# A change to a kernel

A Trainium2 kernel in Tile for eight cores. Each change is traced through the code before it is run; then its result is given, and at the end why.

## The inputs

From the reference program:

~~~python
D_MODEL = 2048
BATCH = 1
SEQ = 256
DEPTH = 1
N_HEADS = 8
HEAD_DIM = 128
V_HEAD_DIM = 2 * HEAD_DIM
QK_WIDTH = N_HEADS * 2 * HEAD_DIM
ATTN_WIDTH = N_HEADS * V_HEAD_DIM
ROPE_THETA = 10000.0
Q_BLOCK = 128
SUBLN_EPS = 1e-5
LAMBDA_STD = 0.1
CONV_CH = D_MODEL
CONV_WIDTH = 31
LN_EPS = 1e-5
D_FF = 4 * D_MODEL
NORM_EPS = 1e-6
NEG_INF = -1e30
IN_WIDTH = 2 * QK_WIDTH + ATTN_WIDTH + 2 * CONV_CH + 2 * D_MODEL
SPLITS = (QK_WIDTH, 2 * QK_WIDTH, 2 * QK_WIDTH + ATTN_WIDTH,
          2 * QK_WIDTH + ATTN_WIDTH + 2 * CONV_CH,
          2 * QK_WIDTH + ATTN_WIDTH + 2 * CONV_CH + D_MODEL)
kernel_name = 'hybrid_diffattn_conformer_gated'
_first_inputs = setup_float32
_narrow_inputs = setup_float32
~~~

The reference program's inputs, by name, type and shape, before any split over the cores:

~~~text
x: bfloat16 [1, 256, 2048]
pre_mix_gain: bfloat16 [1, 2048]
w_in: bfloat16 [1, 2048, 14336]
lambda_q1: bfloat16 [1, 128]
lambda_k1: bfloat16 [1, 128]
lambda_q2: bfloat16 [1, 128]
lambda_k2: bfloat16 [1, 128]
subln_gain: bfloat16 [1, 256]
glu_bias: bfloat16 [1, 4096]
dw_kernel: bfloat16 [1, 31, 2048]
dw_bias: bfloat16 [1, 2048]
conv_ln_gain: bfloat16 [1, 2048]
conv_ln_bias: bfloat16 [1, 2048]
w_conv_out: bfloat16 [1, 2048, 2048]
b_conv_out: bfloat16 [1, 2048]
w_out: bfloat16 [1, 2048, 2048]
post_mix_gain: bfloat16 [1, 2048]
pre_ff_gain: bfloat16 [1, 2048]
w_ff1: bfloat16 [1, 2048, 8192]
w_ff2: bfloat16 [1, 8192, 2048]
post_ff_gain: bfloat16 [1, 2048]
~~~

## The kernel

This version passes the check below. Parts that the changes do not touch are left out, as marked.

~~~python
import contextlib
import numpy as np
import ml_dtypes
import concourse.bass as bass
from concourse import mybir
ALL = ("core_a", "core_b", "hbm")
F32 = mybir.dt.float32
F32R = mybir.dt.float32r
BF = mybir.dt.bfloat16
AF = mybir.ActivationFunctionType
OP = mybir.AluOpType
AX = mybir.AxisListType
GROUPS = [list(range(8))]
def input_shard_spec():
    return {
        "conv_ln_gain": (None, ALL),
        "conv_ln_bias": (None, ALL),
        "b_conv_out": (None, ALL),
        "dw_kernel": (None, None, ALL),
        "dw_bias": (None, ALL),
        "w_conv_out": (None, None, ALL),
        "w_out": (None, None, ALL),
        "w_ff1": (None, None, ALL),
        "w_ff2": (None, ALL, None),
    }
def kernel(tc, ins, outs):
    nc = tc.nc
    V, S, T, G = nc.vector, nc.scalar, nc.tensor, nc.gpsimd
# ... lines 29 to 39 left out
    with contextlib.ExitStack() as st:
        cst = st.enter_context(tc.sbuf_pool(name="cst", bufs=1))
# ... lines 42 to 45 left out
        psB = st.enter_context(tc.psum_pool(name="psB", bufs=4))
        st.enter_context(tc.manual_schedule(engines={mybir.EngineType.PE, mybir.EngineType.SP}))
        SLOT = {"xr": 0, "w_cv": 1, "w_cg": 2, "w_q": 3, "dia0": 4, "dia1": 5, "w_k": 6, "w_v": 7, "w_ga": 8, "w_gc": 9,
# ... lines 49 to 52 left out
        def w8(name, cols=4096):
            return ring.tile([128, cols], BF, name=name, offset=int(SLOT[name] * 8192))
        sent, hold = [], []
        def load(out, in_, depth=None, small=False):
            depth = depth or (6 if len(sent) < 16 else 4)
            i = nc.sync.dma_start(out=out, in_=in_)
            if not small and len(sent) >= depth:
                tc.add_manual_dep(i.ins, sent[-depth].ins.name,
                                  mybir.DependencyInfo(mybir.DependencyClass.Sync, mybir.DependencyReason.DATA),
                                  reason="bounded load queue")
            while hold:
                tc.add_manual_dep(i.ins, hold.pop().ins.name,
# ... lines 65 to 68 left out
        ident = cst.tile([128, 128], BF, name="ident")
        ident = ident[:]
        wtile = cst.tile([128, 128], BF, name="wtile")
        V.memset(wtile[:], 1.0)
        G.affine_select(ident, wtile[:], pattern=[[1, 128]], compare_op=OP.is_equal, fill=0.0, base=0, channel_multiplier=-1)
        vrowA = cst.tile([16, 2, 128], BF, name="vrowA")
# ... lines 75 to 80 left out
        wdw = cst.tile([8, 4, 256], BF, name="wdw")
# ... lines 82 to 84 left out
        def in_piece(nm, t, i, step):
            v = t[:].rearrange("p (c n) -> p c n", c=16)
            load(out=v[:, i * step:(i + 1) * step, :],
                              in_=wsrc[:, i * step:(i + 1) * step, bass.ds(pid * 256 + widx[nm] * 2048, 256)])
            return v
        def load_in(nm, pieces=4):
            t = w8("w_" + nm)
            for i in range(pieces):
                v = in_piece(nm, t, i, 16 // pieces)
            return v
        def load_x(i):
            load(out=xr[:, :, 512 * i:512 * i + 512], in_=xsrc[:, :, 512 * i:512 * i + 512])
# ... lines 97 to 108 left out
        vrowB = cst.tile([32, 128], BF, name="vrowB")
        pidg = G.partition_id()
        def own(nm, row, off=0):
            G.dma_start(out=vrowB[row:row + 2, :], in_=ins[nm][0, bass.ds(pidg * 256 + off, 256)].rearrange("(c p) -> c p", p=128))
# ... lines 113 to 119 left out
        rp = cst.tile([128, 512], F32, name="rp")
# ... lines 121 to 124 left out
        negm = cst.tile([128, 128], BF, name="negm")
# ... lines 126 to 128 left out
        lamr = cst.tile([1, 4, 128], BF, name="lamr")
# ... lines 130 to 136 left out
        w["gc"] = wgc[:].rearrange("p (c n) -> p c n", c=16)
        def load_w(nm, src, cols, pieces=4):
            t = w8(nm)
            n = 4096 // cols
            v = t[:].rearrange("p (c n) -> p c n", n=cols)
            s = max(1, n // pieces)
            cp = 1024 if n < pieces else cols
            for i in range(0, n, s):
                for c0 in range(0, cols, cp):
                    load(out=v[:, i:i + s, c0:c0 + cp], in_=src[:, i:i + s, c0:c0 + cp])
            return v
# ... lines 148 to 154 left out
        blk32 = cst.tile([128, 128], F32, name="blk32")
        permT = cst.tile([128, 135], BF, name="permT")
        xrow = cst.tile([128, 2, 256], BF, name="xrow")
        gpostB = cst.tile([128, 256], BF, name="gpostB")
        gpfB = cst.tile([128, 256], BF, name="gpfB")
        def piece(dst, src):
            return lambda: load(out=dst, in_=src)
        def ff1_piece(i, j):
            def go():
                if j == 0:
                    ff1.append(w8(f"ff1_{i}")[:].rearrange("p (c n) -> p c n", n=1024))
                load(out=ff1[i][:, j:j + 1, :], in_=ff1s[:, 4 * i + j:4 * i + j + 1, :])
            return go
        def ff2_piece(i, c):
            def go():
                if c == 0:
                    ff2.append(w8(f"ff2_{i}")[:].rearrange("p (c n) -> p c n", n=512))
                load(out=ff2[i][:, c:c + 2, :], in_=ff2s[:, c:c + 2, 512 * i:512 * i + 512])
            return go
        def tabs():
            load(out=blk32[:], in_=tab_blk[:], small=True)
            load(out=permT[:], in_=tab_perm[:], small=True)
            for h in range(2):
                load(out=xrow[:, h, :], in_=ins["x"][0, bass.ds(pid * 16 + 128 * h, 16), :].rearrange("r (g c) -> (r g) c", c=256), small=True)
            load(out=gpostB[:], in_=ins["post_mix_gain"][0].rearrange("(o g c) -> o g c", o=1, c=256).broadcast_to([16, 8, 256]), small=True)
            load(out=gpfB[:], in_=ins["post_ff_gain"][0].rearrange("(o g c) -> o g c", o=1, c=256).broadcast_to([16, 8, 256]), small=True)
        todo = [lambda i=i: in_piece("ga", wga, i, 4) for i in range(2, 4)]
        todo += [lambda i=i: in_piece("gc", wgc, i, 4) for i in range(4)]
        todo += [piece(wco[:, i:i + 4, :], wcos[:, i:i + 4, :]) for i in range(0, 16, 4)]
        todo += [piece(wout[:, i:i + 4, :], wouts[:, i:i + 4, :]) for i in range(0, 16, 4)]
        todo += [ff1_piece(i, j) for i in range(4) for j in range(4)]
        todo += [ff2_piece(0, c) for c in range(0, 8, 2)] + [tabs]
        todo += [ff2_piece(i, c) for i in range(1, 4) for c in range(0, 8, 2)]
        def pump(n, gate=None):
            if gate is not None:
                hold.append(gate)
            for _ in range(min(n, len(todo))):
                todo.pop(0)()
        eye32 = cst.tile([128, 128], F32, name="eye32")
        V.tensor_copy(eye32[:], ident)
        eye32 = eye32[:]
        ones32 = cst.tile([128, 128], F32, name="ones32")
        G.memset(ones32[:], 1.0)
        onesr = cst.tile([128, 128], F32R, name="onesr")
        G.tensor_copy(onesr[:], ones32[:])
        onesr = onesr[:]
        eps6 = cst.tile([128, 1], F32, name="eps6")
        G.memset(eps6[:], 1e-6)
        onec = cst.tile([128, 1], BF, name="onec")
        V.memset(onec[:], 1.0 / 2048)
        onec = onec[:]
        half = cst.tile([128, 8], F32, name="nhalf")
        V.memset(half[:], -0.5)
        cpad = cst.tile([128, 2, 287], BF, name="cpad")
        V.memset(cpad[:, :, 0:31], 0.0)
        id4 = cst.tile([128, 32], BF, name="id4")
        with nc.allow_low_precision("sum of one 1 and three 0"):
            V.tensor_reduce(id4[:], ident.rearrange("p (c m) -> p m c", c=4), AX.X, OP.add)
        def rsqrt(out, in_, n):
            return G.tensor_tensor(out, in_, half[:, 0:n], OP.pow)
        def rsqrt_act(out, in_, **kw):
            S.activation(out, in_, AF.Abs_reciprocal_sqrt, **kw)
        def diag(cols):
            dg = wk.tile([128, 2, 128], F32R, name="dg", tag="dg", bufs=2)
            for i, c in enumerate(cols):
                if isinstance(c, tuple):
                    V.tensor_scalar(dg[:, i, :], eye32, c[0], c[1], OP.mult, OP.mult)
                else:
                    last = V.tensor_scalar(dg[:, i, :], eye32, c, None, OP.mult)
                    if len(last_copy) == 2:
                        last_copy.append(last)
            return dg[:, 0:len(cols), :]
        def bcast(dst_ps, dg):
            T.matmul(dst_ps, lhsT=onesr, rhs=dg, start=True, stop=True)
        def warm(n):
            wp = psB.tile([128, 512], F32, name="wp", tag="pb")
            for i in range(n):
                T.matmul(wp[:].rearrange("p (a b) -> p a b", b=128), lhsT=wtile[:], rhs=wtile[:].rearrange("p (o b) -> p o b", o=1).broadcast_to([128, 4, 128]), start=True, stop=True)
        warm(5)
        xss = cst.tile([128, 2, 4], F32, name="xss")
        junk = cst.tile([128, 512], BF, name="junk")
        uT = cst.tile([128, 16, 256], BF, name="uT")
        xg2 = cst.tile([128, 16, 256], BF, name="xg2")
        gA = cst.tile([128, 32], F32, name="gA")
        g_pre, g_ff = gA[:, 0:16], gA[:, 16:32]
        pts = []
        def xpose(q, mid=None):
            n = 2
            pt = psB.tile([128, 4, 256], BF, name="pt", tag="pb")
            for c in range(4):
                if c == 2 and mid:
                    mid()
                for t in range(2):
                    T.transpose(pt[:, c, 128 * t:128 * t + 128], xr[:, t, 512 * q + 128 * c:512 * q + 128 * c + 128], ident)
            for c in range(0, 4, n):
                V.tensor_tensor(uT[:, 4 * q + c:4 * q + c + n, :], pt[:, c:c + n, :],
                                g_pre[:, 4 * q + c:4 * q + c + n].rearrange("p (c o) -> p c o", o=1).broadcast_to([128, n, 256]), OP.mult)
            pts.append(pt)
        last_copy = [None]
        def xcopy(q):
            for c in range(4):
                last_copy[0] = S.activation(xg2[:, 4 * q + c, :], pts[q][:, c, :], AF.Copy, scale=g_ff[:, 4 * q + c:4 * q + c + 1])
        def xsq(q):
            for t in range(2):
                S.activation(junk[:], xr[:, t, 512 * q:512 * q + 512], AF.Square, accum_out=xss[:, t, q:q + 1])
        def u_(c):
            return uT[:, c, :]
        def proj(wv, act, name, lo=0, hi=256, mid=None):
            p = psA.tile([128, 2, 256], F32, name=name, tag="pa")
            for c in range(16):
                if mid and c in mid:
                    mid[c]()
                for t in range(2):
                    T.matmul(p[:, t, lo:hi], lhsT=wv[:, c, 128 * t:128 * t + 128], rhs=act(c),
                             start=(c == 0 and t == 0), stop=(c == 15), skip_group_check=True)
            return p
        def gains(i):
            pgA = psB.tile([128, 16], BF, name="pgA", tag="pb")
            T.transpose(pgA[:], vrowA[:, i, :], ident[0:16, 0:16])
            (S.copy if i else V.tensor_copy)(gA[:, 16 * i:16 * i + 16], pgA[:])
        act_order = contextlib.ExitStack()
        act_order.enter_context(tc.manual_schedule(engines={mybir.EngineType.Activation, mybir.EngineType.DVE}))
        xpose(0, lambda: gains(0))
        xsq(0)
        dw4 = cst.tile([128, 8, 8], BF, name="dw4")
# ... lines 280 to 286 left out
        def taps():
            pd = psA.tile([128, 8, 8], F32, name="pd", tag="pa")
            for b in range(8):
                for q in range(4):
                    T.matmul(pd[32 * q:32 * q + 32, b, :], lhsT=wdw[:, q, 32 * b:32 * b + 32], rhs=ident[0:8, 0:8], start=True, stop=True, skip_group_check=True)
            pds.append(pd)
        def dw4_copy():
            V.tensor_scalar(dw4[:], pds[0][:], 0.5, None, OP.mult)
        def mid8():
            taps()
            xpose(3)
            dw4_copy()
            xsq(3)
            xcopy(1)
            xcopy(2)
            xcopy(3)
            act_order.close()
        def mid4():
            xpose(2)
            xsq(2)
        pcv = proj(w["cv"], u_, "pcv", mid={3: mid4, 8: mid8})
        vT_ = cst.tile([128, 18], F32, name="vT_")
        cc = cst.tile([128, 10], F32, name="ccols")
# ... lines 310 to 312 left out
        rB = cst.tile([128, 256], F32, name="rB")
        cosr, sinr = cosb, sinb
        rstdc = cst.tile([128, 2], F32, name="rstdc")
        def cg4():
            pgB = psB.tile([128, 32], BF, name="pgB", tag="pb")
            T.transpose(pgB[:, 0:18], vrowB[0:18, :], ident[0:18, 0:18])
            V.tensor_copy(vT_[:], pgB[:, 0:18])
            V.tensor_scalar(cc[:, 0:2], vT_[:, 2:4], 0.5, None, OP.mult)
            V.tensor_scalar(cc[:, 2:6], vT_[:, 4:8], 0.5, None, OP.mult)
            V.tensor_scalar(cc[:, 6:8], vT_[:, 12:14], 0.4, None, OP.mult)
            V.tensor_tensor(cc[:, 8:10], vT_[:, 14:16], vT_[:, 16:18], OP.mult)
        def cg12():
            rstd = cst.tile([128, 2, 2], F32, name="rstd")
            G.tensor_tensor(rstd[:], xss[:, :, 0:2], xss[:, :, 2:4], OP.add)
            G.tensor_tensor(rstd[:, :, 0], rstd[:, :, 0], rstd[:, :, 1], OP.add)
            G.tensor_scalar(rstd[:, :, 1], rstd[:, :, 0], 1.0 / 2048, 1e-6, OP.mult, OP.add)
            last_copy.append(rsqrt(rstdc[:], rstd[:, :, 1], 2))
            dgs["u"] = diag([rstdc[:, t:t + 1] for t in range(2)])
        dgs = {}
        def cg14():
            pr = psB.tile([128, 256], F32, name="pr", tag="pb")
            bcast(pr[:].rearrange("p (t s) -> p t s", t=2), dgs["u"])
            V.tensor_copy(rB[:], pr[:])
        pcg = proj(w["cg"], u_, "pcg", mid={0: cg12, 7: cg4, 10: cg14})
        b_val, b_co, dwb = vT_[:, 0:2], vT_[:, 8:10], vT_[:, 10:12]
        hb_gate, hln_g, hln_b, sub4, ggo = cc[:, 0:2], cc[:, 2:4], cc[:, 4:6], cc[:, 6:8], cc[:, 8:10]
        def two(ap, n=256):
            return ap.rearrange("p (o s) -> p o s", o=1).broadcast_to([128, 2, n])
        for b in range(4, 8):
            with tc.issue_after(last_copy[1].ins):
                G.tensor_tensor(W4[:, b], id4[:].rearrange("p (o m) -> p o m", o=1).broadcast_to([128, 8, 32]),
                                dw4[:, b, :].rearrange("p (g o) -> p g o", o=1).broadcast_to([128, 8, 32]), OP.mult)
        zv = wk.tile([128, 2, 256], F32, name="zv", tag="zz")
        zg = wk.tile([128, 2, 256], F32, name="zg", tag="zz")
        zgi = V.tensor_tensor(zg[:], pcg[:], two(rB[:]), OP.mult)
        with tc.issue_after(zgi.ins):
            V.tensor_tensor(zv[:], pcv[:], two(rB[:]), OP.mult)
        for t in range(2):
            V.tensor_scalar(zv[:, t, :], zv[:, t, :], b_val[:, t:t + 1], None, OP.add)
        sg = wk.tile([128, 2, 256], F32, name="sg", tag="sg")
        for t in range(2):
            S.activation(sg[:, t, :], zg[:, t, :], AF.Tanh, scale=0.5, bias=hb_gate[:, t:t + 1])
        for t in range(2):
            cpi = V.scalar_tensor_tensor(cpad[:, t, 31:287], sg[:, t, :], 1.0, zv[:, t, :], OP.add, OP.mult)
        def rope(p, o, name, lo, hi):
            n = hi - lo
            a = wk.tile([128, 2, 256], F32, name=name + "a", tag="zz")
            b = wk.tile([128, 2, 256], F32, name=name + "b", tag="zz2")
            V.tensor_tensor(a[:, :, 0:n], p[:, :, lo:hi], two(cosr[:, lo:hi], n), OP.mult)
            for i, j in [(0, 64), (64, 0)]:
                V.tensor_tensor(b[i:i + 64, :, 0:n], p[j:j + 64, :, lo:hi],
                                sinr[i:i + 64, lo:hi].rearrange("p (o s) -> p o s", o=1).broadcast_to([64, 2, n]), OP.mult)
            V.tensor_tensor(o[:, :, lo:hi], a[:, :, 0:n], b[:, :, 0:n], OP.add)
        spi = []
        def spread():
            x4 = X4.rearrange("p (t c) n -> p t c n", t=2)
            for i in range(16):
                q, c = i % 4, i // 4
                e = "VSGVVVSVGVVSVGVV"[i]
                o, z = x4[32 * q:32 * q + 32, :, c, :], cpad[32 * c:32 * c + 32, :, 28 + q:284 + q]
                if e == "S":
                    S.activation(o, z, AF.Copy)
                elif e == "G":
                    G.tensor_copy(o, z)
                else:
                    spi.append(V.tensor_copy(o, z))
        qT = cst.tile([128, 2, 256], BF, name="qT")
        kT = cst.tile([128, 2, 256], BF, name="kT")
        spread()
        with tc.issue_after(spi[-1].ins):
            V.tensor_tensor(rp[0:64].rearrange("p (i s) -> p i s", i=2), rp[0:64].rearrange("p (i s) -> p i s", i=2),
                            rB[0:64].rearrange("p (o s) -> p o s", o=1).broadcast_to([64, 2, 256]), OP.mult)
            V.tensor_copy(rp[64:128], rp[0:64])
            V.tensor_scalar(rp[0:64, 256:512], rp[0:64, 256:512], -1.0, None, OP.mult)
        pq = proj(w["q"], u_, "pq")
        lam = cst.tile([1, 8], F32, name="lam")
        lj = cst.tile([1, 2, 128], F32, name="lj")
        with tc.issue_after(spi[-1].ins):
            for i in range(2):
                V.tensor_tensor(lj[:, i, :], lamr[:, 2 * i, :], lamr[:, 2 * i + 1, :], OP.mult)
        V.reduce_sum(lam[:, 0:2], lj[:], axis=AX.X)
        S.activation(lam[:, 2:4], lam[:, 0:2], AF.Exp)
        V.tensor_tensor(lam[:, 4:5], lam[:, 3:4], lam[:, 2:3], OP.subtract)
        V.tensor_scalar(lam[:, 4:5], lam[:, 4:5], -0.2, None, OP.add)
        lamc = cst.tile([128, 1], F32, name="lamc")
        neglam = lamc[:]
        def lam_all():
            plam = psB.tile([128, 1], F32, name="plam", tag="pb")
            T.matmul(plam[:], lhsT=ones32[0:1, :], rhs=lam[0:1, 4:5], start=True, stop=True)
            V.tensor_copy(lamc[:], plam[:])
        rope(pq, qT, "q", 0, 256)
        scl = float(128 ** -0.5)
        aT = cst.tile([128, 384], BF, name="aT")
        ma = cst.tile([128, 2, 256], F32, name="ma")
        P = cst.tile([128, 2, 256], F32, name="P")
        gate = {"ga": cst.tile([128, 2, 256], F32, name="gga"), "gc": cst.tile([128, 2, 256], F32, name="ggc")}
        att = {}
        def scores(b):
            nk = 128 * (b + 1)
            ps = psB.tile([128, 2, 256], F32, name="ps", tag="pb")
            for m in range(2):
                T.matmul(ps[:, m, 0:nk], lhsT=qT[:, m, 128 * b:128 * b + 128], rhs=kT[:, m, 0:nk], start=(m == 0), stop=False, skip_group_check=True)
                T.matmul(ps[:, m, nk - 128:nk], lhsT=ident, rhs=negm, start=False, stop=True, skip_group_check=True)
            att["s%d" % b] = ps
        def maxes(b):
            nk = 128 * (b + 1)
            ps = att["s%d" % b]
            mx = wk.tile([128, 2], F32, name="mx", tag="mx")
            V.reduce_max(mx[:], ps[:, :, 0:nk], axis=AX.X)
            V.tensor_scalar(mx[:], mx[:], -scl, None, OP.mult)
            att["s%d" % b] = ps, mx
        def exps(b):
            nk = 128 * (b + 1)
            ps, mx = att["s%d" % b]
            p = wk.tile([128, 2, 256], F32, name="p", tag="p")
            l = wk.tile([128, 2], F32, name="l", tag="l")
            for m in range(2):
                S.activation(p[:, m, 0:nk], ps[:, m, 0:nk], AF.Exp, scale=scl, bias=mx[:, m:m + 1], accum_out=l[:, m:m + 1])
            att["s%d" % b] = p, l
        def softmax(b):
            nk = 128 * (b + 1)
            p, l = att["s%d" % b]
            r = wk.tile([128, 2], F32, name="r", tag="r")
            V.reciprocal(r[:], l[:])
            V.tensor_tensor(r[:, 1:2], r[:, 1:2], neglam, OP.mult)
            att["s%d" % b] = p, r
        def softmax_b(b):
            nk = 128 * (b + 1)
            p, r = att["s%d" % b]
            a = wk.tile([128, 256], BF, name="a", tag="a")
            V.tensor_scalar(p[:, 1, 0:nk], p[:, 1, 0:nk], r[:, 1:2], None, OP.mult)
            V.scalar_tensor_tensor(a[:, 0:nk], p[:, 0, 0:nk], r[:, 0:1], p[:, 1, 0:nk], OP.mult, OP.add)
            att[b] = a
        def atrans(b):
            nk = 128 * (b + 1)
            pat = psB.tile([128, 256], BF, name="pat", tag="pb")
            for kb in range(b + 1):
                T.transpose(pat[:, 128 * kb:128 * kb + 128], att[b][:, 128 * kb:128 * kb + 128], ident)
            S.activation(aT[:, 128 * b:128 * b + nk], pat[:, 0:nk], AF.Copy)
        def aout(b):
            po = psB.tile([128, 256], F32, name="po", tag="pb")
            for kb in range(b + 1):
                T.matmul(po[:], lhsT=aT[:, 128 * b + 128 * kb:128 * b + 128 * kb + 128], rhs=vS[:, kb, :], start=(kb == 0), stop=(kb == b))
            oss = wk.tile([128, 2], F32, name="oss", tag="oss")
            S.activation(junk[:, 0:256], po[:], AF.Square, accum_out=oss[:, 0:1])
            G.tensor_scalar(oss[:, 0:1], oss[:, 0:1], 1.0 / 256, 1e-5, OP.mult, OP.add)
            rsqrt(oss[:, 1:2], oss[:, 0:1], 1)
            att["o%d" % b] = po, oss
        def aout_b(b):
            po, oss = att["o%d" % b]
            on = wk.tile([128, 256], BF, name="on", tag="on")
            S.activation(on[:], po[:], AF.Copy, scale=oss[:, 1:2])
            att["o%d" % b] = on
        def otrans(b):
            pot = psB.tile([128, 2, 128], BF, name="pot", tag="pb")
            on = att["o%d" % b]
            for t in range(2):
                T.transpose(pot[:, t, :], on[:, 128 * t:128 * t + 128], ident)
            lo, hi = 128 * b, 128 * b + 128
            V.tensor_tensor(ma[:, :, lo:hi], gate["ga"][:, :, lo:hi], pot[:], OP.mult)
        st.enter_context(tc.manual_schedule(engines={mybir.EngineType.DVE, mybir.EngineType.Activation}))
        cr = cst.tile([128, 2, 256], BF, name="cr")
        csq = cst.tile([128, 2, 256], BF, name="csq")
        ldg = {}
        def conv():
            for t in range(2):
                pc = psB.tile([128, 256], F32, name="pc", tag="pb")
                for g in range(7, -1, -1):
                    z = 28 - 4 * g
                    for c in range(4):
                        T.matmul(pc[32 * c:32 * c + 32, z:], lhsT=W4[:, 4 * t + c, g, :], rhs=X4[:, 4 * t + c, 0:256 - z],
                                 start=(g == 7), stop=(g == 0), skip_group_check=True)
                S.activation(cr[:, t, :], pc[:], AF.Identity, bias=dwb[:, t:t + 1])
                S.activation(csq[:, t, :], pc[:], AF.Square, bias=dwb[:, t:t + 1])
        lall = xch.tile([128, 8, 4], F32, name="lall")
        def ln_stats():
            pst = psB.tile([128, 4], F32, name="pst", tag="pb")
            for h in range(2):
                for s_, src in enumerate([cr, csq]):
                    for t in range(2):
                        T.matmul(pst[:, 2 * s_ + h:2 * s_ + h + 1], lhsT=src[:, t, 128 * h:128 * h + 128], rhs=onec, start=(t == 0), stop=(t == 1))
            lst = cst.tile([128, 4], F32, name="lst")
            gate_i = S.copy(lst[:], pst[:])
            with tc.collective(replica_groups=GROUPS, shared_outs=[lall[:]], sems=1, stream="ln") as col:
                n = col.remote_dma_broadcast_einops(lall[:], lst[:], remote_sem=col.sems[0], repeat="R p f -> S p R f")
                col.wait_inc(col.sems[0], n, acquire=[lall[:]])
            return gate_i
        lnv = cst.tile([128, 12], F32, name="lnv")
        def ln_var():
            V.tensor_reduce(lnv[:, 0:4], lall[:].rearrange("p r f -> p f r"), AX.X, OP.add)
            V.tensor_tensor(lnv[:, 4:6], lnv[:, 0:2], lnv[:, 0:2], OP.mult)
            V.tensor_tensor(lnv[:, 6:8], lnv[:, 2:4], lnv[:, 4:6], OP.subtract)
            V.tensor_scalar(lnv[:, 8:10], lnv[:, 6:8], 0.0, 1e-5, OP.max, OP.add)
            rsqrt(lnv[:, 10:12], lnv[:, 8:10], 2)
        def ln_diag(h):
            r = lnv[:, 10 + h:11 + h]
            ldg[h] = diag([r, (r, lnv[:, h:h + 1])])
        cs = cst.tile([128, 2, 2, 128], BF, name="cs")
        call = {}
        def ln_bcast(h):
            plr = psB.tile([128, 2, 128], F32, name="plr", tag="pb")
            bcast(plr[:], ldg[h])
            return plr
        def ln_norm(h, plr):
            rs = slice(128 * h, 128 * h + 128)
            cn = wk.tile([128, 2, 128], F32, name="cn", tag="zz")
            V.tensor_tensor(cn[:], cr[:, :, rs], plr[:, 0:1, :].broadcast_to([128, 2, 128]), OP.mult)
            V.tensor_tensor(cn[:], cn[:], plr[:, 1:2, :].broadcast_to([128, 2, 128]), OP.subtract)
            return cn
        def ln_tanh(h, cn):
            cth = wk.tile([128, 2, 128], F32, name="cth", tag="sg")
            for t in range(2):
                S.activation(cth[:, t, :], cn[:, t, :], AF.Tanh, scale=hln_g[:, t:t + 1], bias=hln_b[:, t:t + 1])
            return cth
        lnch = {}
        def ln_ch(h, cn):
            ch = wk.tile([128, 2, 128], F32, name="ch", tag="zz2")
            for t in range(2):
                if h:
                    S.activation(ch[:, t, :], cn[:, t, :], AF.Identity, scale=hln_g[:, t:t + 1], bias=hln_b[:, t:t + 1])
                else:
                    V.tensor_scalar(ch[:, t, :], cn[:, t, :], hln_g[:, t:t + 1], hln_b[:, t:t + 1], OP.mult, OP.add)
            lnch[h] = ch
        def ln_silu(h, cn, cth, mid=None):
            ch = lnch[h]
            if mid:
                mid()
            i = V.scalar_tensor_tensor(cs[:, h], cth[:], 1.0, ch[:], OP.add, OP.mult)
            call[h] = gather("call" + "AB"[h], cs[:, h], "c%d" % h)
            return i
        def gather(nm, src, stream):
            dst = w8(nm, 2048)[:].rearrange("p (r t c) -> p r t c", t=2, r=8)
            with tc.collective(replica_groups=GROUPS, shared_outs=[dst], sems=1, stream=stream) as col:
                n = col.remote_dma_broadcast_einops(dst, src, remote_sem=col.sems[0], repeat="R p t f -> S p R t f")
                col.wait_inc(col.sems[0], n, acquire=[dst])
            return dst
        def gate_evict(nm, p, lo, hi, base=0):
            z = wk.tile([128, 2, 256], F32, name="z" + nm, tag="zz")
            V.tensor_tensor(z[:, :, lo:hi], p[:, :, lo - base:hi - base], two(rB[:, lo:hi], hi - lo), OP.mult)
            S.activation(gate[nm][:, :, lo:hi], z[:, :, lo:hi], AF.Tanh, scale=0.5)
        def u_half(h):
            return lambda c: uT[:, c, 128 * h:128 * h + 128]
        def cat(tl):
            return lambda c: tl[:, c // 2, c % 2, :]
        def ga_evict(h, p):
            gate_evict("ga", p, 128 * h, 128 * h + 128, 128 * h)
        def ga_scale(h):
            lo, hi = 128 * h, 128 * h + 128
            for t in range(2):
                S.activation(gate["ga"][:, t, lo:hi], gate["ga"][:, t, lo:hi], AF.Identity, scale=sub4[:, t:t + 1], bias=sub4[:, t:t + 1])
        def gc_evict(h, p):
            gate_evict("gc", p, 128 * h, 128 * h + 128, 128 * h)
        def gc_scale(h):
            lo, hi = 128 * h, 128 * h + 128
            S.activation(P[:, :, lo:hi], gate["gc"][:, :, lo:hi], AF.Copy, scale=0.5, bias=0.5)
        mT = cst.tile([128, 2, 2, 128], BF, name="mT")
        mall = {}
        def conv_out(h, mid=None):
            lo, hi = 128 * h, 128 * h + 128
            pco = proj(wco, cat(call[h]), "pco", 0, 128, mid=mid)
            mc = wk.tile([128, 2, 128], F32, name="mc", tag="zz2")
            for t in range(2):
                V.scalar_tensor_tensor(mc[:, t, :], pco[:, t, 0:128], b_co[:, t:t + 1], P[:, t, lo:hi], OP.add, OP.mult)
            i = V.tensor_tensor(mT[:, h], mc[:], ma[:, :, lo:hi], OP.add)
            mall[h] = gather("mall" + "AB"[h], mT[:, h], "m%d" % h)
            return i
        yT = cst.tile([128, 2, 2, 128], BF, name="yT")
        yg = cst.tile([128, 2, 2, 128], BF, name="yg")
        ysall, yall, ydg = {}, {}, {}
        ysq_ = {}
        def w_out(h, mid=None, after=None):
            py = proj(wout, cat(mall[h]), "py", 0, 128, mid=mid)
            ysq = wk.tile([128, 2, 128], BF, name="ysq", tag="ysq")
            S.activation(ysq[:], py[:, :, 0:128], AF.Square)
            if after:
                after()
            for t in range(2):
                V.tensor_scalar(yg[:, h, t, :], py[:, t, 0:128], ggo[:, t:t + 1], None, OP.mult)
            S.activation(yT[:, h], py[:, :, 0:128], AF.Copy)
            ysq_[h] = ysq
        def w_stat(h):
            ysq = ysq_[h]
            pys = psB.tile([128, 1], F32, name="pys", tag="pb")
            for t in range(2):
                T.matmul(pys[:], lhsT=ysq[:, t, :], rhs=onec, start=(t == 0), stop=(t == 1))
            yst = wk.tile([128, 1], F32, name="yst", tag="yst")
            i = V.tensor_copy(yst[:], pys[:])
            dst = w8("yall" + "AB"[h], 2048)[:].rearrange("p (r t c) -> p r t c", t=2, r=8)
            ysall[h] = xch.tile([128, 8, 1], F32, name="ysall%d" % h)
            with tc.collective(replica_groups=GROUPS, shared_outs=[dst, ysall[h][:]], sems=2, stream="y%d" % h) as col:
                n2 = col.remote_dma_broadcast_einops(ysall[h][:], yst[:], remote_sem=col.sems[1], repeat="R p f -> S p R f")
                n = col.remote_dma_broadcast_einops(dst, yg[:, h], remote_sem=col.sems[0], repeat="R p t f -> S p R t f")
                col.wait_inc(col.sems[1], n2, acquire=[ysall[h][:]])
                col.wait_inc(col.sems[0], n, acquire=[dst])
            yall[h] = dst
            return i
        def y_sum(h):
            ysum = wk.tile([128, 2], F32, name="ysum", tag="ysum")
            V.tensor_reduce(ysum[:, 0:1], ysall[h][:].rearrange("p r f -> p f r"), AX.X, OP.add)
            if h:
                rsqrt_act(ysum[:, 1:2], ysum[:, 0:1], bias=eps6[:])
            else:
                V.tensor_scalar(ysum[:, 0:1], ysum[:, 0:1], 1e-6, None, OP.add)
                rsqrt(ysum[:, 1:2], ysum[:, 0:1], 1)
            ydg[h] = ysum
        def y_diag(h):
            ydg[h] = diag([ydg[h][:, 1:2]])
        def y_bcast(h):
            pa_ = psB.tile([128, 128], F32, name="pa_", tag="pb")
            bcast(pa_[:].rearrange("p (o s) -> p o s", o=1), ydg[h])
            return pa_
        def ff_in(h, pa_, groups=[(0, 1), (1, 1), (2, 2), (4, 2), (6, 2)]):
            lo, hi = 128 * h, 128 * h + 128
            for r0, n in groups:
                tt = wk.tile([128, 4, 128], BF, name="tt", tag="tt", bufs=2)
                V.tensor_tensor(tt[:, 0:2 * n, :], yall[h][:, r0:r0 + n].rearrange("p r t c -> p (r t) c"),
                                pa_[:].rearrange("p (o s) -> p o s", o=1).broadcast_to([128, 2 * n, 128]), OP.mult)
                xs = xg2[:, 2 * r0:2 * r0 + 2 * n, lo:hi]
                V.tensor_tensor(xs, tt[:, 0:2 * n, :], xs, OP.add)
        fT = cst.tile([128, 8, 256], BF, name="fT")
        def ff1_evict(h, i, pf):
            lo, hi = 128 * h, 128 * h + 128
            for k in range(0, 4, 2):
                rl = wk.tile([128, 2, 128], F32, name="rl", tag="rl", bufs=2)
                S.activation(rl[:], pf[:, k:k + 2, :], AF.Relu)
                V.tensor_tensor(fT[:, 4 * i + k:4 * i + k + 2, lo:hi], rl[:], rl[:], OP.mult)
        pfs = {}
        def ff1_half(h, mid, blocks):
            lo, hi = 128 * h, 128 * h + 128
            pf = [psA.tile([128, 4, 128], F32, name=f"pf{i}", tag="pa") for i in range(2)]
            pfs[h] = pf
            for i, cr_ in blocks:
                for c in cr_:
                    if (i, c) in mid:
                        mid[(i, c)]()
                    for j in (range(8) if i is None else range(4 * i, 4 * i + 4)):
                        T.matmul(pf[j // 4][:, j % 4, :], lhsT=ff1[c // 4][:, c % 4, 128 * j:128 * j + 128], rhs=xg2[:, c, lo:hi],
                                 start=(c == 0 and j % 4 == 0), stop=(c == 15), skip_group_check=True)
                if i is not None:
                    ff1_evict(h, i, pf[i])
        hs = cst.tile([128, 10], F32, name="hs")
        hrow = cst.tile([128, 2, 256], F32, name="hrow")
        rsq = cst.tile([128, 4], F32, name="rsq")
        def squares(src, k):
            for rt in range(2):
                S.activation(junk[:, 0:256], src[:, rt, :], AF.Square, accum_out=rsq[:, k + rt:k + rt + 1])
        def rowsum(k):
            pp = psB.tile([128, 2], F32, name="ppr", tag="pb")
            T.matmul(pp[:], lhsT=blk32[:], rhs=rsq[:, k:k + 2], start=True, stop=True)
            return pp
        def hrow_a():
            pp = rowsum(0)
            rsqrt_act(hs[:, 2:4], pp[:], scale=1.0 / 2048, bias=eps6[:])
            for rt in range(2):
                V.scalar_tensor_tensor(hrow[:, rt, :], yrow[:, rt, :], hs[:, 2 + rt:3 + rt], gpostB[:], OP.mult, OP.mult)
            V.tensor_tensor(hrow[:], hrow[:], xrow[:], OP.add)
        def hrow_b():
            pp = rowsum(2)
            V.tensor_scalar(hs[:, 4:6], pp[:], 1.0 / 2048, 1e-6, OP.mult, OP.add)
            V.scalar_tensor_tensor(hs[:, 8:10], hs[:, 4:6], 1e-6, hs[:, 4:6], OP.mult, OP.mult)
        fin = cst.tile([128, 2, 256], BF, name="fin")
        outv = outs[0][0].rearrange("(t s r) (g c) -> t (r g) s c", t=2, s=8, r=16, c=256)
        frA = cst.tile([128, 256], BF, name="frA")
        def sum_rows(i, src, groups):
            with tc.collective(replica_groups=GROUPS, shared_outs=[frA[:]], shared_ins=[src], sems=1, stream="s%d" % i) as col:
                n = 0
                for k, g in enumerate(groups):
                    n += col.remote_dma_broadcast_einops(frA[g::8], src[:, 256 * k:256 * k + 256], remote_sem=col.sems[0], reduce="R (S p) c -> S p c", op=OP.add)
                col.wait_inc(col.sems[0], n, acquire=[frA[:]])
        def ff2_first(mid={}):
            fp = w8("fp0", 2048)
            pq = {}
            for n4, js in [(0, range(4)), (1, range(4)), (0, range(4, 8)), (1, range(4, 8)), (2, range(8)), (3, range(8))]:
                if js[0] == 0:
                    pq[n4] = psA.tile([128, 512], F32, name="pff2", tag="pa")
                for j in js:
                    if (n4, j) in mid:
                        mid[(n4, j)]()
                    T.matmul(pq[n4][:], lhsT=fT[:, j, 0:128], rhs=ff2[n4][:, j, :], start=(j == 0), stop=(j == 7))
                if js[-1] == 7:
                    S.activation(fp[:, 512 * n4:512 * n4 + 512], pq[n4][:], AF.Copy)
                    if n4:
                        g = 0 if n4 == 1 else 2 * n4
                        sum_rows(n4, fp[:, 256 * g:512 * n4 + 512], range(g, 2 * n4 + 2))
        def ff2_second(mid={}):
            fp = w8("fp1", 2048)
            parts = []
            pq = {}
            for n4, js in [(0, range(4)), (1, range(4)), (0, range(4, 8)), (1, range(4, 8)), (2, range(8))]:
                if js[0] == 0:
                    pq[n4] = psA.tile([128, 512], F32, name="pff2", tag="pa")
                for j in js:
                    if (n4, j) in mid:
                        mid[(n4, j)]()
                    T.matmul(pq[n4][:], lhsT=fT[:, j, 128:256], rhs=ff2[n4][:, j, :], start=(j == 0), stop=(j == 7))
                if js[-1] == 7:
                    S.activation(fp[:, 512 * n4:512 * n4 + 512], pq[n4][:], AF.Copy)
                    if n4 == 1:
                        parts.append(scatter(1, 0, fp[:, 0:1024], 1024))
                    elif n4 == 2:
                        parts.append(scatter(1, 1, fp[:, 1024:1536], 512))
            for i in range(2):
                c0 = 1536 + 256 * i
                pq_ = psA.tile([128, 256], F32, name="pff2", tag="pa")
                for j in range(8):
                    T.matmul(pq_[:], lhsT=fT[:, j, 128:256], rhs=ff2[3][:, j, 256 * i:256 * i + 256], start=(j == 0), stop=(j == 7))
                pend["copy"] = S.activation(fp[:, c0:c0 + 256], pq_[:], AF.Copy)
                parts.append(scatter(1, 2 + i, fp[:, c0:c0 + 256], 256))
            return parts
        def scatter(rt, i, src, n):
            r = w8(f"rc{rt}{i}", n)[:]
            with tc.collective(replica_groups=GROUPS, shared_outs=[r], sems=1, stream="r%d%d" % (rt, i)) as col:
                n = col.remote_dma_broadcast_einops(r, src, remote_sem=col.sems[0], rearrange="R (S p) c -> S (R p) c")
                col.wait_inc(col.sems[0], n, acquire=[r])
            return r
        def reduce(fr, parts, i):
            g0 = [0, 4, 6, 7][i]
            for g in range(g0, [4, 6, 7, 8][i]):
                T.matmul(fr[:], lhsT=permT[:, 7 - g:135 - g], rhs=parts[i][:, 256 * (g - g0):256 * (g - g0) + 256], start=(g == 0), stop=(g == 7))
        pend = {}
        def finish_a(rt, parts):
            fr = frA
            if rt:
                fr = psB.tile([128, 256], F32, name="frp", tag="pb")
                for i in range(4):
                    reduce(fr, parts, i)
            fs = cst.tile([128, 6], F32, name=f"fs{rt}")
            S.activation(junk[:, 0:256], fr[:], AF.Square, accum_out=fs[:, 0:1])
            ft = wk.tile([128, 256], F32, name="ft", tag="ft")
            V.tensor_tensor(ft[:], fr[:], gpfB[:], OP.mult)
            pend[rt] = fs, ft
        stores = []
        def finish_b(rt):
            fs, ft = pend[rt]
            pp = psB.tile([128, 1], F32, name="ppf", tag="pb")
            T.matmul(pp[:], lhsT=blk32[:], rhs=fs[:, 0:1], start=True, stop=True)
            rsqrt_act(fs[:, 3:4], pp[:], scale=1.0 / 2048, bias=hs[:, 8 + rt:9 + rt])
            V.scalar_tensor_tensor(fin[:, rt, :], ft[:], fs[:, 3:4], hrow[:, rt, :], OP.mult, OP.add)
            fall = w8(f"fall{rt}", 2048)[:].rearrange("p (r c) -> p r c", r=8)
            n = 4 if rt else 1
            for i in range(n):
                rows_ = slice(128 // n * i, 128 // n * (i + 1))
                with tc.collective(replica_groups=GROUPS, shared_outs=[fall[rows_]], sems=1, stream="f%d%d" % (rt, i)) as col:
                    m = col.remote_dma_broadcast_einops(fall[rows_], fin[rows_, rt, :], remote_sem=col.sems[0], repeat="R p c -> S p R c")
                    col.wait_inc(col.sems[0], m, acquire=[fall[rows_]])
                stores.append((rt, i, fall, rows_))
        def store(after=None):
            while stores:
                rt, i, fall, rows_ = stores.pop(0)
                o = nc.sync.dma_start(out=outv[rt][rows_], in_=fall[rows_])
                if after is not None:
                    tc.add_manual_dep(o.ins, after.ins.name, mybir.DependencyInfo(mybir.DependencyClass.Sync, mybir.DependencyReason.DATA),
                                      reason="store behind the exchange")
        sv = {}
        vS = cst.tile([128, 2, 256], BF, name="vS")
        def v_half(h, mid):
            pv = psA.tile([128, 256], F32, name="pv", tag="pa")
            for c in range(16):
                if c in mid:
                    mid[c]()
                T.matmul(pv[:], lhsT=uT[:, c, 128 * h:128 * h + 128], rhs=w["v"][:, c, :], start=(c == 0), stop=(c == 15))
            S.activation(vS[:, h, :], pv[:], AF.Copy, scale=rstdc[:, h:h + 1])
        def norm(h):
            sv["cn%d" % h] = ln_norm(h, ln_bcast(h))
        def tanh(h):
            sv["ct%d" % h] = ln_tanh(h, sv["cn%d" % h])
        def silu(h, n):
            ln_ch(h, sv["cn%d" % h])
            pump(n, ln_silu(h, sv["cn%d" % h], sv["ct%d" % h]))
        def attA():
            scores(0)
            maxes(0)
            exps(0)
        def soft(b):
            softmax(b)
            softmax_b(b)
        pk = proj(w["k"], u_, "pk", mid={2: conv, 5: lambda: pump(8, ln_stats())})
        ln_var()
        ln_diag(0)
        rope(pk, kT, "k", 0, 128)
        v_half(0, {3: lambda: (norm(0), tanh(0)), 11: attA, 14: lam_all})
        silu(0, 8)
        soft(0)
        rope(pk, kT, "k", 128, 256)
        sv["ga"] = proj(w["ga"], u_half(0), "pga", 0, 128, mid={})
        def aoutA():
            aout(0)
            ga_evict(0, sv["ga"])
            ga_scale(0)
        def att1():
            scores(1)
            maxes(1)
            ln_diag(1)
        pgc_ = proj(w["gc"], u_half(0), "pgc", 0, 128, mid={1: lambda: atrans(0), 5: aoutA, 11: att1})
        aout_b(0)
        exps(1)
        gc_evict(0, pgc_)
        gc_scale(0)
        def otr0():
            otrans(0)
            soft(1)
        pump(3, conv_out(0, {6: otr0}))
        v_half(1, {4: lambda: atrans(1), 8: lambda: norm(1)})
        tanh(1)
        def wA():
            aout(1)
            w_out(0)
        sv["ga"] = proj(w["ga"], u_half(1), "pga", 0, 128, mid={1: lambda: silu(1, 1), 8: wA, 12: lambda: pump(5, w_stat(0))})
        aout_b(1)
        ga_evict(1, sv["ga"])
        ga_scale(1)
        pgc_ = proj(w["gc"], u_half(1), "pgc", 0, 128, mid={8: lambda: y_sum(0), 9: lambda: otrans(1)})
        y_diag(0)
        gc_evict(1, pgc_)
        gc_scale(1)
        sq_ = wk.tile([128, 1], F32, name="sq_", tag="sq_")
        S.activation(sq_[:], gate["gc"][:, 1, 255:256], AF.Abs_reciprocal_sqrt, scale=0.0, bias=eps6[:])
        def first():
            sv["pa"] = y_bcast(0)
            ff_in(0, sv["pa"], [(0, 1), (1, 1), (2, 1)])
        pump(5, conv_out(1, {4: first}))
        ff_in(0, sv["pa"], [(3, 1), (4, 2), (6, 2)])
        def sum1():
            y_sum(1)
            y_diag(1)
        ff1_half(0, {(None, 7): lambda: w_out(1), (None, 9): lambda: pump(99, w_stat(1)), (None, 12): sum1, (None, 14): lambda: sv.update(pb=y_bcast(1))}, [(None, range(16))])
        ff_in(1, sv["pb"], [(0, 1), (1, 1), (2, 2)])
        for i in range(2):
            ff1_evict(0, i, pfs[0][i])
        ff_in(1, sv["pb"], [(4, 2), (6, 2)])
        yr = cst.tile([128, 2, 256], BF, name="yr")
        yrow = xch.tile([128, 2, 256], BF, name="yrow")
        def rows():
            for rt in range(2):
                pyr = psB.tile([128, 256], BF, name="pyr", tag="pb")
                for t in range(2):
                    T.transpose(pyr[:, 128 * t:128 * t + 128], yT[:, rt, t, :], ident)
                S.activation(yr[:, rt, :], pyr[:], AF.Copy)
            with tc.collective(replica_groups=GROUPS, shared_outs=[yrow[:]], sems=1, stream="yr") as col:
                n = col.remote_dma_broadcast_einops(yrow[:], yr[:], remote_sem=col.sems[0], rearrange="R (S p) t c -> S (p R) t c")
                col.wait_inc(col.sems[0], n, acquire=[yrow[:]])
        ff1_half(1, {(None, 2): rows, (1, 8): lambda: squares(yrow, 0)}, [(None, range(8)), (0, range(8, 16)), (1, range(8, 16))])
        ff2_first({(0, 2): hrow_a, (0, 6): lambda: squares(hrow, 2), (3, 0): hrow_b})
        frB = ff2_second({(0, 5): lambda: finish_a(0, None), (2, 1): lambda: finish_b(0)})
        finish_a(1, frB)
        store(pend["copy"])
        finish_b(1)
        store()
~~~

## The check

Each version is built for the chip and then run in the instruction-level simulator with its race detector on. The run must end, and the outputs must be finite and agree with the reference within bounds. A version can fail by a data race, a semaphore race, a deadlock, NaN or inf, wrong values, a read of memory that it has not written, or a refusal by the build. The simulator fills memory that was never written with NaN and refuses most reads of bytes that still belong to an earlier tile. Tile gives a tile its slot at its first write; tiles of one tag take their slots in the order in which the code first writes them, while other ready work may be reordered; a deadlock over slots is found when the kernel is built.

## Change 1, to the kernel above

~~~diff
--- before.py
+++ after.py
@@ -393,12 +393,13 @@
         V.reduce_sum(lam[:, 0:2], lj[:], axis=AX.X)
         S.activation(lam[:, 2:4], lam[:, 0:2], AF.Exp)
         V.tensor_tensor(lam[:, 4:5], lam[:, 3:4], lam[:, 2:3], OP.subtract)
-        V.tensor_scalar(lam[:, 4:5], lam[:, 4:5], -0.2, None, OP.add)
+        lamf = cst.tile([1, 1], F32R, name="lamf")
+        V.tensor_scalar(lamf[:], lam[:, 4:5], -0.2, None, OP.add)
         lamc = cst.tile([128, 1], F32, name="lamc")
         neglam = lamc[:]
         def lam_all():
             plam = psB.tile([128, 1], F32, name="plam", tag="pb")
-            T.matmul(plam[:], lhsT=ones32[0:1, :], rhs=lam[0:1, 4:5], start=True, stop=True)
+            T.matmul(plam[:], lhsT=onesr[0:1, :], rhs=lamf[:], start=True, stop=True)
             V.tensor_copy(lamc[:], plam[:])
         rope(pq, qT, "q", 0, 256)
         scl = float(128 ** -0.5)
@@ -646,19 +647,23 @@
                     if (i, c) in mid:
                         mid[(i, c)]()
                     for j in (range(8) if i is None else range(4 * i, 4 * i + 4)):
+                        if j == 4 and (i, c + 0.5) in mid:
+                            mid[(i, c + 0.5)]()
                         T.matmul(pf[j // 4][:, j % 4, :], lhsT=ff1[c // 4][:, c % 4, 128 * j:128 * j + 128], rhs=xg2[:, c, lo:hi],
                                  start=(c == 0 and j % 4 == 0), stop=(c == 15), skip_group_check=True)
                 if i is not None:
                     ff1_evict(h, i, pf[i])
         hs = cst.tile([128, 10], F32, name="hs")
         hrow = cst.tile([128, 2, 256], F32, name="hrow")
-        rsq = cst.tile([128, 4], F32, name="rsq")
+        rsq = cst.tile([128, 4], F32R, name="rsq")
+        blkr = cst.tile([128, 128], F32R, name="blkr")
         def squares(src, k):
             for rt in range(2):
-                S.activation(junk[:, 0:256], src[:, rt, :], AF.Square, accum_out=rsq[:, k + rt:k + rt + 1])
+                with nc.allow_low_precision("sums of squares, rounded to float32r for the matmul"):
+                    S.activation(junk[:, 0:256], src[:, rt, :], AF.Square, accum_out=rsq[:, k + rt:k + rt + 1])
         def rowsum(k):
             pp = psB.tile([128, 2], F32, name="ppr", tag="pb")
-            T.matmul(pp[:], lhsT=blk32[:], rhs=rsq[:, k:k + 2], start=True, stop=True)
+            T.matmul(pp[:], lhsT=blkr[:], rhs=rsq[:, k:k + 2], start=True, stop=True)
             return pp
         def hrow_a():
             pp = rowsum(0)
@@ -736,18 +741,20 @@
                 fr = psB.tile([128, 256], F32, name="frp", tag="pb")
                 for i in range(4):
                     reduce(fr, parts, i)
-            fs = cst.tile([128, 6], F32, name=f"fs{rt}")
-            S.activation(junk[:, 0:256], fr[:], AF.Square, accum_out=fs[:, 0:1])
+            fs = cst.tile([128, 2], F32, name=f"fs{rt}")
+            fq = cst.tile([128, 1], F32R, name=f"fq{rt}")
+            with nc.allow_low_precision("sums of squares, rounded to float32r for the matmul"):
+                S.activation(junk[:, 0:256], fr[:], AF.Square, accum_out=fq[:, 0:1])
             ft = wk.tile([128, 256], F32, name="ft", tag="ft")
             V.tensor_tensor(ft[:], fr[:], gpfB[:], OP.mult)
-            pend[rt] = fs, ft
+            pend[rt] = fs, ft, fq
         stores = []
         def finish_b(rt):
-            fs, ft = pend[rt]
+            fs, ft, fq = pend[rt]
             pp = psB.tile([128, 1], F32, name="ppf", tag="pb")
-            T.matmul(pp[:], lhsT=blk32[:], rhs=fs[:, 0:1], start=True, stop=True)
-            rsqrt_act(fs[:, 3:4], pp[:], scale=1.0 / 2048, bias=hs[:, 8 + rt:9 + rt])
-            V.scalar_tensor_tensor(fin[:, rt, :], ft[:], fs[:, 3:4], hrow[:, rt, :], OP.mult, OP.add)
+            T.matmul(pp[:], lhsT=blkr[:], rhs=fq[:], start=True, stop=True)
+            rsqrt_act(fs[:, 0:1], pp[:, 0:1], scale=1.0 / 2048, bias=hs[:, 8 + rt:9 + rt])
+            V.scalar_tensor_tensor(fin[:, rt, :], ft[:], fs[:, 0:1], hrow[:, rt, :], OP.mult, OP.add)
             fall = w8(f"fall{rt}", 2048)[:].rearrange("p (r c) -> p r c", r=8)
             n = 4 if rt else 1
             for i in range(n):
@@ -790,7 +797,7 @@
         ln_var()
         ln_diag(0)
         rope(pk, kT, "k", 0, 128)
-        v_half(0, {3: lambda: (norm(0), tanh(0)), 11: attA, 14: lam_all})
+        v_half(0, {5: lambda: (norm(0), tanh(0)), 13: attA, 15: lam_all})
         silu(0, 8)
         soft(0)
         rope(pk, kT, "k", 128, 256)
@@ -803,7 +810,7 @@
             scores(1)
             maxes(1)
             ln_diag(1)
-        pgc_ = proj(w["gc"], u_half(0), "pgc", 0, 128, mid={1: lambda: atrans(0), 5: aoutA, 11: att1})
+        pgc_ = proj(w["gc"], u_half(0), "pgc", 0, 128, mid={3: lambda: atrans(0), 7: aoutA, 11: att1})
         aout_b(0)
         exps(1)
         gc_evict(0, pgc_)
@@ -811,13 +818,10 @@
         def otr0():
             otrans(0)
             soft(1)
-        pump(3, conv_out(0, {6: otr0}))
-        v_half(1, {4: lambda: atrans(1), 8: lambda: norm(1)})
+        pump(3, conv_out(0, {8: otr0}))
+        v_half(1, {5: lambda: atrans(1), 8: lambda: norm(1)})
         tanh(1)
-        def wA():
-            aout(1)
-            w_out(0)
-        sv["ga"] = proj(w["ga"], u_half(1), "pga", 0, 128, mid={1: lambda: silu(1, 1), 8: wA, 12: lambda: pump(5, w_stat(0))})
+        sv["ga"] = proj(w["ga"], u_half(1), "pga", 0, 128, mid={1: lambda: silu(1, 1), 8: lambda: aout(1), 10: lambda: w_out(0), 15: lambda: pump(5, w_stat(0))})
         aout_b(1)
         ga_evict(1, sv["ga"])
         ga_scale(1)
@@ -830,12 +834,12 @@
         def first():
             sv["pa"] = y_bcast(0)
             ff_in(0, sv["pa"], [(0, 1), (1, 1), (2, 1)])
-        pump(5, conv_out(1, {4: first}))
+        pump(5, conv_out(1, {6: first}))
         ff_in(0, sv["pa"], [(3, 1), (4, 2), (6, 2)])
         def sum1():
             y_sum(1)
             y_diag(1)
-        ff1_half(0, {(None, 7): lambda: w_out(1), (None, 9): lambda: pump(99, w_stat(1)), (None, 12): sum1, (None, 14): lambda: sv.update(pb=y_bcast(1))}, [(None, range(16))])
+        ff1_half(0, {(None, 7.5): lambda: w_out(1), (None, 9): lambda: pump(99, w_stat(1)), (None, 12): sum1, (None, 14): lambda: sv.update(pb=y_bcast(1))}, [(None, range(16))])
         ff_in(1, sv["pb"], [(0, 1), (1, 1), (2, 2)])
         for i in range(2):
             ff1_evict(0, i, pfs[0][i])
@@ -851,9 +855,10 @@
             with tc.collective(replica_groups=GROUPS, shared_outs=[yrow[:]], sems=1, stream="yr") as col:
                 n = col.remote_dma_broadcast_einops(yrow[:], yr[:], remote_sem=col.sems[0], rearrange="R (S p) t c -> S (p R) t c")
                 col.wait_inc(col.sems[0], n, acquire=[yrow[:]])
+            G.tensor_copy(blkr[:], blk32[:])
         ff1_half(1, {(None, 2): rows, (1, 8): lambda: squares(yrow, 0)}, [(None, range(8)), (0, range(8, 16)), (1, range(8, 16))])
         ff2_first({(0, 2): hrow_a, (0, 6): lambda: squares(hrow, 2), (3, 0): hrow_b})
-        frB = ff2_second({(0, 5): lambda: finish_a(0, None), (2, 1): lambda: finish_b(0)})
+        frB = ff2_second({(0, 5): lambda: finish_a(0, None), (2, 2): lambda: finish_b(0)})
         finish_a(1, frB)
         store(pend["copy"])
         finish_b(1)
~~~

### Trace

1. The hunks, in the diff's order.
 - Lambda: new `lamf` [1,1] F32R. The DVE add of -0.2 writes it instead of `lam[:, 4:5]`. The `plam` matmul takes `onesr[0:1, :]` and `lamf[:]`.
 - `ff1_half`: a call point at `j == 4` with key `(i, c + 0.5)`.
 - `rsq` becomes F32R [128,4]; `blkr` is a new F32R [128,128]; `squares` accumulates into `rsq` under `allow_low_precision`; `rowsum` uses `blkr`.
 - `finish_a`/`finish_b`: `fs` shrinks from 6 columns to 2; new `fq0`, `fq1` [128,1] F32R hold the sums; the `ppf` matmul uses `blkr` and `fq`.
 - Call points: `v_half(0)` 3/11/14 to 5/13/15; `pgc` 1/5 to 3/7; `otr0` 6 to 8; `atrans(1)` 4 to 5; `wA` splits into 8 and 10; `w_stat(0)` 12 to 15; `first` 4 to 6; `w_out(1)` 7 to 7.5; `finish_b(0)` (2,1) to (2,2).
 - `rows` ends with `G.tensor_copy(blkr[:], blk32[:])`.

2. Lambda values. `lam[:, 4:5]` is written by the subtract, then read by `V.tensor_scalar(lamf[:], lam[:, 4:5], -0.2, None, OP.add)`. `lamf` is fully written, being one element. Does anything still read `lam[:, 4:5]` expecting the -0.2? The only later reader was the `plam` matmul, and it now names `lamf`. The contraction has K = 1 on partition 0 for both operands, M = 128, N = 1; each of 128 outputs is 1.0 times the value in `lamf`. `onesr` is written by `G.tensor_copy(onesr[:], ones32[:])` early in the kernel. The value reaches `lamc` through the same copy, so the data flow is whole.

3. Is the new matmul legal? Both operands are F32R, both in SBUF at partition 0, and the output is F32 in PSUM. `bcast` already pairs `onesr` with an F32R diagonal, but there N is 128 or 256. Here N = 1, and also N = 1 in `ppf`; N = 2 in `rowsum`. The Trainium skill gives up to 512 moving columns and no lower bound or evenness rule for float32r. No printed line confirms that a single float32r column is accepted, so this remains an open risk and not a finding.

4. Float32r producers. `lamf` is written by DVE as F32R, `blkr` by Pool as F32R, `rsq` and `fq` by ScalarE's accumulator as F32R. No F32 tile is reinterpreted. The narrower accumulator outputs stand inside `nc.allow_low_precision`, in `squares` and in `finish_a`, so the builder's low-precision check is addressed at both places. The Trainium skill says ScalarE adds fp32 results in its accumulator, so only the stored sum is rounded, not each addition.

5. Precision. The sums of squares feed `1/sqrt(sum/2048 + eps)`, where a relative rounding error halves. `blk32` comes from a table in left-out lines; used as block sums scaled later by `1.0 / 2048`, its role suggests zeros and ones, but the entries are not printed. Lambda itself loses only float32r rounding. These errors are small beside the BF16 tiles such as `fin`, `aT` and `xg2`.

6. Who writes `blkr` before its first read? The copy is at the end of `rows`, called at `(None, 2)` of `ff1_half(1)`. The first read is `rowsum(0)` in `hrow_a`, at `(0, 2)` of `ff2_first`, later in code. `blk32` is loaded in `tabs`; the todo list is drained by `pump(99, w_stat(1))` at `(None, 9)` of `ff1_half(0)`, before `rows`. Both dependencies are on tiles, hence tracked. Could the Pool copy be moved? Pool is not among the manually scheduled engines, but its source and its reader bind it. GpSimd touches only SBUF here. Closed by the order `tabs`, `rows`, `hrow_a`.

7. Can the Pool copy be caught in a cycle? If the collective's wait sits on Pool, the copy would follow the arrival of `yrow`. That arrival needs remote sends of `yr`, which come from PE transposes and ACT copies in the same `rows`; none of these reads `blkr`. PE first needs `blkr` at `hrow_a`, which already needs `rsq[:, 0:2]` from `yrow`. No edge returns.

8. `rsq` columns. `squares(yrow, 0)` at `(1, 8)` writes columns 0 and 1; `rowsum(0)` reads 0:2. `squares(hrow, 2)` at `(0, 6)` writes 2 and 3; `hrow_b` at `(3, 0)` reads 2:4. Each pair is written before its matmul in code.

9. `finish_a`/`finish_b`. For rt = 0, at `(0, 5)`, `fq0[:, 0:1]` is written from `frA`; at `(2, 2)` the matmul reads `fq0[:]`, one column, all written. The output `pp` is [128,1], so `pp[:, 0:1]` is in bounds. `fs[:, 0:1]` is first written by `rsqrt_act` and then read by the DVE instruction; column 1 is never read. Bias `hs[:, 8:9]` comes from `hrow_b` in `ff2_first`. For rt = 1, `fq1` is written in `finish_a(1, frB)` and bias is `hs[:, 9:10]`, also written by the two-column op. The 3-tuple in `pend` is unpacked as three; `pend["copy"]` is a separate key. Closed.

10. Half-step key. In `ff1_half(0)` i is None and j runs 0..7. At c = 7, j = 4 the key `(None, 7.5)` is found: `w_out(1)` is placed after four matmuls into `pf[0]`. At c = 0 the key `(None, 0.5)` is absent. At c = 15 `(None, 15.5)` is absent. In `ff1_half(1)`, block i = 1 starts at j = 4 and looks for `(1, 8.5)` and later, all absent. The call runs once. `pf[0]` and `pf[1]` were first written at c = 0, `py` afterwards, so the psA order stays pf0, pf1, py.

11. psB has 4 slots and PE is in code order, so does a shift change the order of first writes? Around `v_half(0)`: plr, ps, plam, as before. In `pgc`: pat, po, ps at 3, 7, 11, as before at 1, 5, 11. Then pot in `conv_out(0)`, pat and plr in `v_half(1)` at 5 and 8, po at 8 of `pga`, then pys at 15. The relative order matches the earlier version everywhere. No new wait of a PE instruction on a later one appears.

12. DVE and ACT are also in code order at that stage. Splitting `wA` keeps `aout(1)` before `w_out(0)`; only PE matmuls c = 8 and 9 come between. `w_stat(0)` at 15 is still a valid index of `range(16)`, as is `lam_all` at 15. `lamc` is therefore written before `soft(0)`. The `dg` tag, with two slots, keeps its order of diagonals. `y_sum(0)` comes in the following `pgc`, after `w_stat(0)`.

13. Loads and collectives. `pump` calls keep their order and counts, so the SP sequence is unchanged; the part of `load` left out is not altered. `finish_b(0)` at `(2, 2)` still follows the n4 = 1 scatter and precedes the n4 = 2 scatter. No semaphore is added or shared.

14. Space: `blkr` adds 512 bytes per partition, with `lamf` and two `fq` tiles adding a small padded amount; the pool total cannot be formed.

15. Weighing: data flow, slots and order all close. The riskiest new access is the single-column float32r matmul in `lam_all` and `finish_b`; its bytes are closed by the writes of `lamf[:]` and `fq[:, 0:1]`, while acceptance of N = 1 has no printed confirmation. A pass is forecast, with a refusal by the build as the main alternative.

Verdict before the run: it passes the check (chance of passing: 60 in 100).

### Result

The version passed the check.

## Why change 1 passed

A near version read memory that it had not written, or went out of bounds:

~~~text
concourse.bass_interp.WorkerFailure: Worker process crashed during simulation: 1 (exit code 1), 2 (exit code 1), 3 (exit code 1), 4 (exit code 1), 5 (exit code 1), 6 (exit code 1), 7 (exit code 1), 8 (exit code 1)
Worker 1 raised RuntimeError: Attempt to read data for sbuf tensor blk32_187 (id: 24) accessed memory that's uninitialized
(The other workers' errors are in this exception's `raised`, and on stderr.)
~~~

From that version to this one (the hunks that bear on the fault; 6 others are left out):

~~~diff
--- before.py
+++ after.py
@@ -657,5 +658,4 @@
         rsq = cst.tile([128, 4], F32R, name="rsq")
         blkr = cst.tile([128, 128], F32R, name="blkr")
-        G.tensor_copy(blkr[:], blk32[:])
         def squares(src, k):
             for rt in range(2):
@@ -857,7 +856,8 @@
                 n = col.remote_dma_broadcast_einops(yrow[:], yr[:], remote_sem=col.sems[0], rearrange="R (S p) t c -> S (p R) t c")
                 col.wait_inc(col.sems[0], n, acquire=[yrow[:]])
+            G.tensor_copy(blkr[:], blk32[:])
         ff1_half(1, {(None, 2): rows, (1, 8): lambda: squares(yrow, 0)}, [(None, range(8)), (0, range(8, 16)), (1, range(8, 16))])
         ff2_first({(0, 2): hrow_a, (0, 6): lambda: squares(hrow, 2), (3, 0): hrow_b})
-        frB = ff2_second({(0, 5): lambda: finish_a(0, None), (2, 1): lambda: finish_b(0)})
+        frB = ff2_second({(0, 5): lambda: finish_a(0, None), (2, 2): lambda: finish_b(0)})
         finish_a(1, frB)
         store(pend["copy"])
~~~

The place most easily broken is the first use of `blk32` under its new reader. `blkr` is filled by `G.tensor_copy(blkr[:], blk32[:])`, and `blk32` is filled only by `load(out=blk32[:], in_=tab_blk[:], small=True)` inside `tabs`. `tabs` is a queued closure, run when `pump` reaches it; the drain is `pump(99, w_stat(1))` at `(None, 9)` of `ff1_half(0, ...)`.

The near version made the copy directly under the `blkr` tile, before the calls that run `tabs`. In trace order the read had no earlier writer, so Tile had no write to make it wait for. All eight workers crashed, and worker 1 names the tensor: "Attempt to read data for sbuf tensor blk32_187 ... uninitialized".

This version makes the copy at the end of `rows`, called at `(None, 2)` of `ff1_half(1, ...)`, after the drain. Load, copy and `rowsum` then follow in code order and get their dependencies. The deciding rule, from the message and Tile's dependency tracking, is that, of the writes to a tile, this tracking makes a read wait only for those traced before it.

The passing run also shows that the builder and simulator accept one float32r column in `lam_all` and `finish_b`. That says nothing about the chip.

The trace in hindsight. Step 6 decided it: it put `tabs`, `rows` and `hrow_a` in order, which is what the near version lacked. One step is false in a detail. Step 5 says that the sums of squares feed `1/sqrt(sum/2048 + eps)`, so that a relative error halves. That holds for the sums of `yrow` in `hrow_a` and for `fq`, but not for the sums of `hrow`: `hrow_b` forms `sum/2048 + 1e-6`, squares it and scales it by `1e-6` into `hs[:, 8:10]`, the bias of the last reciprocal square root. There the relative error of the sum about doubles, in a term that only plays the part of the eps.

The condition in step 7 does not arise, since `col.wait_inc` by default executes nothing and holds no engine.

Step 5 guessed the entries of `blk32`, whose table is in left-out lines; step 14 formed no space total. The result settles the doubt of steps 3 and 15, for builder and simulator only, about a float32r matmul with N = 1.

To carry over. When a change adds a copy of a tile that a deferred load fills, find the call that actually runs that load and check that the copy is traced after it, not merely after the tile is declared.
